# A change to a kernel

A Trainium2 kernel in raw Bass. Each change is traced through the code before it is run; then its result is given, and at the end why.

## The inputs

From the reference program:

~~~python
D_MODEL = 1024
BATCH = 1
SEQ = 1024
DEPTH = 2
GRID_W = 64
CTX_LEN = 256
N_EVEN = (DEPTH + 1) // 2
N_ODD = DEPTH // 2
D_FF = -(-(8 * D_MODEL) // (3 * 256)) * 256
NORM_EPS = 1e-6
D_HY = D_MODEL // 2
HY_ORDER = 2
HY_SHORT = 3
HY_EMB = 33
HY_BANDS = (HY_EMB - 1) // 2
HY_FILTER_ORDER = 64
HY_FAST_DECAY = 0.3
HY_SLOW_DECAY = 1.5
HY_TARGET = 1e-2
MLA_HEADS = 8
MLA_NOPE = 64
MLA_ROPE = 32
MLA_V = 64
MLA_Q_RANK = 384
MLA_KV_RANK = 256
MLA_SCALE = (MLA_NOPE + MLA_ROPE) ** -0.5
ROPE_AXIS = MLA_ROPE // 2
ROPE_BASE = 10000.0
Q_BLOCK = 128
EVEN_IN = (HY_ORDER + 1) * D_HY + MLA_Q_RANK + MLA_KV_RANK + MLA_ROPE
EVEN_MIX = D_HY + MLA_HEADS * MLA_V
D_RNN = 1280
RG_BLOCKS = 10
RG_BW = D_RNN // RG_BLOCKS
RG_CONV = 4
RG_C = 8.0
kernel_name = 'hybrid_hyena_mla_rglru_flow_block'
~~~

The reference program's inputs, by name, type and shape:

~~~text
x: float32 [1, 1024, 1024]
c: float32 [1, 1024]
ctx: float32 [1, 256, 1024]
c_ctx: float32 [1024]
ada_w: float32 [2, 1024, 6144]
ada_b: float32 [2, 6144]
norm1_g: float32 [2, 1024]
norm2_g: float32 [2, 1024]
ffn_w_in: float32 [2, 1024, 5632]
ffn_w_out: float32 [2, 2816, 1024]
ev_w_in: float32 [1, 1024, 2208]
hy_short_w: float32 [1, 3, 1536]
hy_short_b: float32 [1, 1536]
hy_w1: float32 [1, 33, 64]
hy_b1: float32 [1, 64]
hy_w2: float32 [1, 64, 64]
hy_b2: float32 [1, 64]
hy_w3: float32 [1, 64, 1024]
hy_freq: float32 [1, 64]
hy_bias: float32 [1, 2, 512]
mla_q_norm_g: float32 [1, 384]
mla_w_uq: float32 [1, 384, 768]
mla_kv_norm_g: float32 [1, 256]
mla_w_ukv: float32 [1, 256, 1024]
mla_qk_g_q: float32 [1, 96]
mla_qk_g_k: float32 [1, 96]
ev_w_out: float32 [1, 1024, 1024]
rg_w_in: float32 [1, 1024, 2560]
rg_conv_w: float32 [1, 4, 1280]
rg_conv_b: float32 [1, 1280]
rg_w_a: float32 [1, 2, 10, 128, 128]
rg_b_a: float32 [1, 2, 1280]
rg_w_x: float32 [1, 2, 10, 128, 128]
rg_b_x: float32 [1, 2, 1280]
rg_lambda: float32 [1, 2, 1280]
rg_w_out: float32 [1, 1280, 1024]
~~~

## The kernel

This version passes the check below. Parts that the changes do not touch are left out, as marked.

~~~python
import math
from contextlib import ExitStack, contextmanager
import numpy as np
import concourse.bass as bass
from concourse import mybir
F32 = mybir.dt.float32
F32R = mybir.dt.float32r
ACT = mybir.ActivationFunctionType
ALU = mybir.AluOpType
AX_X = mybir.AxisListType.X
P = 128
D = 1024
KT = D // P
LAT, CTX = 1024, 256
T = LAT + CTX
NT = T // P
# ... lines 17 to 28 left out
D_RNN = 1280
RT = D_RNN // P
# ... lines 31 to 33 left out
BANK = 512
CHUNKS = {T: [(0, 512), (512, 512), (1024, 256)], LAT: [(0, 512), (512, 512)]}
# ... lines 36 to 64 left out
for _name, _len in (("ident", P), ("ones", P), ("mods", 2 * 96), ("coef", 4 * 32), ("gains", 4 * KT), ("ada_b", 2 * 48),
                    ("hy_w", 12 * 3), ("hy_b", 12), ("mlp", 3), ("cc", 16), ("silu_c", KT * 32), ("pick", 2),
                    ("g_lat", 5), ("rg_w", 40), ("rg_b", 10), ("rg_ba", 40), ("rg_lam", 20), ("rg_sp", 80),
                    ("stat", 16), ("rstd", 16), ("late", 2 * (LATE + BOTH)), ("rows", D // 2)):
    CONSTS[_name] = (_at, _len)
    _at += -(-_len // 8) * 8
assert _at <= SS0
class Phase:
    def __init__(self, name, pairs, uses):
        self.name, self.pairs, self.uses = name, pairs, uses
ROUNDS, KH = 2, KT // 2
TAIL = HT - ROUNDS * KT
# ... lines 77 to 83 stand in the diff
    _p.w0, _p.a0, _p.last = _w, _a, _p is PHASES[-1]
    _w += _p.pairs
    _a += _p.uses
    PH[_p.name] = _p
ALL_PAIRS = _w
class Steps:
    def __init__(self, eng, sem):
        self.eng, self.sem, self.n, self.extra = eng, sem, 0, 0
    def __call__(self, ins, lag=0):
        self.n += 1
# ... lines 94 to 99 left out
    def loop(self, count, per):
        before = self.n
# ... lines 102 to 104 left out
        assert self.n == before + per, (self.n - before, per)
# ... lines 106 to 114 left out
class Kernel:
    def __init__(self, nc, ctx, dram):
        self.nc, self.ctx, self.d, self.placed, self.past = nc, ctx, dram, {}, []
        self.bank = ctx.enter_context(nc.psum_tensor("bank", [P, 8, BANK], F32))
        self.acc = [self.bank[:, 3 * s:3 * s + 3, :].rearrange("p b n -> p (b n)") for s in range(2)]
# ... lines 120 to 127 left out
        self.ident, self.ones, self.mods, self.coef = c["ident"], c["ones"], c["mods"], c["coef"]
        self.gains, self.ada_b, self.cc, self.silu_c = c["gains"], c["ada_b"], c["cc"], c["silu_c"]
# ... lines 130 to 134 left out
        self.split_hi = [self.sem(f"weights_hi{s}") for s in range(2)]
        self.split_lo = [self.sem(f"weights_lo{s}") for s in range(2)]
        self.half_done, self.hi_ready = self.sem("half_done"), self.sem("hi_ready")
        self.acc_full = [self.sem(f"sums_ready{s}") for s in range(2)]
        self.acc_free = [self.sem(f"sums_read{s}") for s in range(2)]
# ... lines 140 to 151 left out
        assert SS0 + 2304 + 2048 <= S0 + WS
# ... lines 153 to 155 left out
        assert X0 + 9664 + NT * ROPE <= H0
# ... lines 157 to 174 left out
        assert SS0 + 12 * CH <= S0 and 2048 + 10 * CH <= CT * T and 14720 + 12 * CH <= 17792
# ... lines 176 to 178 left out
    def at(self, name, word, shape, dt=F32):
# ... lines 180 to 183 left out
    def sem(self, name):
        return self.ctx.enter_context(self.nc.semaphore(name))
# ... lines 186 to 206 left out
def full(use):
    return use + 2
def split_hi(k, e, s, pair, sem, count):
    e.wait_ge(k.w_full[s], pair * 16 + 16)
    e.wait_ge(sem, count)
    e.activation(k.w_hi[s][:, :], k.w[s][:, :], ACT.Copy).then_inc(k.split_hi[s], 1)
def split_lo(k, e, s, pair):
    e.wait_ge(k.split_hi[s], pair + 1)
    e.tensor_tensor(k.w_lo[s][:, :], k.w[s][:, :], k.w_hi[s][:, :].bitcast(F32), ALU.subtract
                    ).then_inc(k.split_lo[s], 1)
def product(k, e, s, out, kt, rhs, tokens, at=0, stride=P, first=True, last=True, ready=None, base=0):
    for kk in range(kt):
# ... lines 219 to 223 left out
        for n, (w, x) in enumerate(passes):
            for c, m in CHUNKS[tokens]:
# ... lines 226 to 229 left out
def first_pair(k, e, pair, use, rhs, tokens, base):
    for s in range(2):
        e.wait_ge(k.split_lo[s], pair + 1)
        e.wait_ge(k.acc_free[s], use + 1)
    for kk, s in FIRST_ORDER:
# ... lines 235 to 245 left out
        if kk == KT - 1:
            mm.then_inc(k.acc_full[s], 1)
def item(k, e, s, pair, use, rhs, tokens, ready=None, base=0):
    e.wait_ge(k.split_lo[s], pair + 1)
    e.wait_ge(k.acc_free[s], use + 1)
    product(k, e, s, k.acc[s], KT, rhs, tokens, ready=ready, base=base).then_inc(k.acc_full[s], 1)
NORM_TILES = [NT, NT, NT, LAT // P]
SPARE_FIRST, SPARE_AHEAD, SPARE_BEHIND = 36, 20, 10
def spare(k, e, count, bank=0):
    for _ in range(count):
        e.matmul(k.bank[:, bank, 0:P], k.ones[:, :], k.ident[:, :], start=True, stop=True)
def spare_ahead(k, e, ph):
    e.wait_ge(k.acc_free[0], ph.a0 + ph.uses + 1)
    spare(k, e, SPARE_AHEAD)
class Norm:
# ... lines 261 to 264 left out
        self.chunks = CHUNKS[self.tokens]
# ... lines 266 to 329 left out
    def copy_spread(self, k, e):
        for c, (c0, m) in enumerate(self.chunks):
            e.wait_ge(k.bc_full, self.bcs + c + 1)
            e.activation(self.rr[:, c0:c0 + m], k.bank[:, 7 - c % 2, 0:m], ACT.Copy).then_inc(k.rr_ready, 1)
# ... lines 334 to 340 left out
ADA_FIRST = 2 * KT
ADA_EARLY = 48 - ADA_FIRST
EARLY_BUFS = 4
EARLY_COLUMN_STEPS = 6
class Stream:
    def __init__(self, k):
# ... lines 347 to 349 left out
        self.sums, self.read, self.columns = (k.sem(f"ada_{n}") for n in ("sums", "read", "columns"))
# ... lines 351 to 361 left out
    def products(self, k, e, n):
# ... lines 363 to 365 left out
        if n >= 2:
            e.wait_ge(self.read, n - 1)
        for half in range(2):
# ... lines 369 to 373 left out
    def turn(self, k, e, n):
        e.wait_ge(self.read, n + 1)
        e.matmul(self.turned(k, n), self.row[n % 2][:, :], k.c["pick"][:, :], start=True, stop=True).then_inc(self.columns, 1)
    def copy(self, k, e, n):
# ... lines 378 to 380 left out
        e.activation(self.row[n % 2][:, :], self.sums_of(k, n), ACT.Copy).then_inc(self.read, 1)
# ... lines 382 to 390 left out
    def first_columns(self, k, e, steps):
        part = k.mods[:, :].rearrange("p (m w) -> p m w", w=2)[:, 0:ADA_FIRST, :]
        bias = k.ada_b[:, 0:ADA_FIRST].unsqueeze(2).to_broadcast([P, ADA_FIRST, 2])
        steps(e.tensor_tensor(part, part, bias, ALU.add))
        self.scales(k, e, steps, 0)
    def early_columns(self, k, e, steps):
# ... lines 397 to 399 left out
        bias = k.ada_b[:, ADA_FIRST:48].unsqueeze(2).to_broadcast([P, ADA_EARLY, 2])
# ... lines 401 to 407 left out
        for who, first, count in ((0, 0, LATE), (1, LATE, BOTH)):
# ... lines 409 to 411 left out
        for n, who, at in ((2, 0, 0), (2, 1, 0), (3, 0, 24)):
# ... lines 413 to 480 left out
def prologue(k):
# ... lines 482 to 505 left out
    w0 = PH["ev_in"].w0
    STATS_BEHIND, SPREAD_BEHIND = 9, 12
    with nc.Block() as block:
        @block.sync
        def _(e):
# ... lines 511 to 516 left out
            e.dma_start(k.cc[:, :], d["cc"]).then_inc(vectors_landed, 16)
            e.dma_start(lam[:, :], d["rg_lam"]).then_inc(vectors_landed, 16)
            e.dma_start(k.c["pick"][:, :], d["pick"]).then_inc(vectors_landed, 16)
            e.dma_start(k.ones[:, :], d["ones"]).then_inc(ones_landed, 16)
# ... lines 521 to 529 left out
        def _(e):
            for s in range(2):
                e.sem_inc(k.acc_free[s], 1)
                e.sem_inc(k.acc_full[s], 1)
# ... lines 534 to 597 left out
        def _(e):
            e.wait_ge(vectors_landed, 48)
            e.wait_ge(padded, 1)
            e.activation(k.silu_c[:, :].rearrange("p (k w) -> p k w", w=32)[:, :, 0:2],
                         k.cc[:, :].rearrange("p (k w) -> p k w", w=2), ACT.Silu).then_inc(silu_ready, 1)
# ... lines 603 to 629 left out
            e.activation(k.mods[:, 0:2 * ADA_FIRST], k.bank[:, 3, 0:2 * ADA_FIRST], ACT.Copy).then_inc(mods_read, 1)
# ... lines 631 to 641 left out
FILTER_PASSES = [(order, half) for order in range(2) for half in range(2)]
# ... lines 643 to 653 left out
        at = [(b, kk) for kk in range(4, KT)] + [(b + 1, kk) for kk in (3, 4)]
        for m in range(tiles):
            events[at[m]].append(("tile", p, m))
        at = [(b + 2, kk) for kk in range(2, KT)] + [(b + 3, kk) for kk in (1, 2, 3)]
# ... lines 658 to 661 left out
def even_in(k):
# ... lines 663 to 683 left out
    w0, a0 = ph.w0, ph.a0
# ... lines 685 to 702 left out
    with nc.Block() as block:
# ... lines 704 to 717 left out
        def _(e):
            def filter_inputs(p):
                order, half = FILTER_PASSES[p]
                cols = slice(order * D_HY + half * CH, order * D_HY + (half + 1) * CH)
                e.dma_start(win[:, :, :], d["window"][:, :, half * CH:(half + 1) * CH]).then_inc(pass_landed, 16)
# ... lines 723 to 740 left out
        def _(e):
            def tile(i):
                s, pair = i % 2, i // 2
                e.wait_ge(k.split_lo[s], w0 + pair + 1)
                e.wait_ge(k.acc_free[s], a0 + pair + 1)
                for kk in range(KT):
# ... lines 747 to 751 left out
                    if kk == KT - 1:
                        mm.then_inc(k.acc_full[s], 1)
# ... lines 754 to 793 left out
        def _(e):
            def copy_spectrum(p, g):
                order, half = FILTER_PASSES[p]
# ... lines 797 to 802 left out
                e.activation(out, k.bank[:, 7, :].rearrange("p (n c) -> p n c", n=2), ACT.Copy).then_inc(spec_read, 1)
# ... lines 804 to 808 left out
            for i in range(ITEMS):
# ... lines 810 to 814 left out
                e.wait_ge(k.acc_full[s], full(a0 + pair))
                if i < CONV:
                    e.wait_ge(uc_free, i + 1)
                    e.activation(uc[:, s, :], k.acc[s][:, 0:T], ACT.Identity, scale=taps[:, i, 1:2],
                                 bias=k.hy_b[:, i:i + 1]).then_inc(centre, 1)
                elif i < CONV + LT:
# ... lines 821 to 825 left out
                    e.activation(lat[:, i - CONV, :], k.acc[s][:, 0:T], ACT.Copy).then_inc(k.acc_free[s], 1)
                else:
                    e.activation(rope[0:ROPE, :], k.acc[s][0:ROPE, 0:T], ACT.Copy).then_inc(k.acc_free[s], 1)
                for kk in range(KT if 1 <= i < ITEMS - 1 else 0):
                    for kind, *which in EVENTS[i + 1, kk]:
                        if kind == "spread":
                            q, = which
                            e.wait_ge(c_spread, q + 1)
                            e.activation(c_row[:, q, :], k.bank[:, 6, :], ACT.Copy).then_inc(c_copied, 1)
# ... lines 835 to 837 left out
        def _(e):
# ... lines 839 to 870 left out
            for i in range(ITEMS):
# ... lines 872 to 874 left out
                if i < CONV:
                    e.wait_ge(centre, i + 1)
                    n = 0
                    for a, b in ((0, LAT), (LAT, T)):
                        for tap, lo, hi, sh in ((0, a + 1, b, -1), (2, a, b - 1, 1)):
# ... lines 880 to 885 left out
                            else:
                                ins.then_inc(k.acc_free[s], 1)
                    e.wait_ge(k.acc_free[s], a0 + pair + 2)
# ... lines 889 to 915 left out
def projections_hi(k, e):
    for kk in range(3):
        e.wait_ge(k.m_folded, kk + 1)
        e.activation(k.wq_hi[:, kk, :], k.wq[:, kk, :], ACT.Copy).then_inc(k.m_hi, 1)
    for kk in range(2):
        e.wait_ge(k.m_folded, kk + 4)
        e.activation(k.wkv_hi[:, kk, :], k.wkv[:, kk, :], ACT.Copy).then_inc(k.m_hi, 1)
# ... lines 923 to 929 left out
def latents(k):
# ... lines 931 to 941 left out
    at = R0 + 8000
# ... lines 943 to 952 left out
    kr_full, kr_sq, kr_ms, kr_sd, kr_read, eps_set = (k.stage_sem("m_kr_" + n) for n in ("full", "sq", "ms", "sd", "read", "eps"))
# ... lines 954 to 974 left out
    with nc.Block() as block:
# ... lines 976 to 1036 left out
        def _(e):
# ... lines 1038 to 1041 left out
            def queries_out(t):
                e.wait_ge(trq_full, t + 1)
                e.activation(tokens(qT, t), turned(t % 2, 0), ACT.Copy, scale=gain[0:QD, 0:1]).then_inc(q_out, 1)
            def keys_out(t):
                e.wait_ge(trk_full, t + 1)
                e.activation(tokens(kT, t), turned(t % 2, 1), ACT.Copy, scale=gain[0:QD, 1:2]).then_inc(k_out, 1)
            def high(t):
                cols = slice(t * P, (t + 1) * P)
                e.activation(lat_hi[:, 0:LT, cols], lat[:, :, cols], ACT.Copy).then_inc(hi_done, 1)
# ... lines 1051 to 1059 left out
            e.activation(kr_st[:, 0:NT], kr_st[:, 0:NT], ACT.Sqrt, scale=1.0 / ROPE, bias=eps).then_inc(kr_sd, 1)
            e.wait_ge(sin_landed, 32)
            for t in range(NT):
                s = t % 2
                e.wait_ge(sums, t + 1)
                e.activation(st[:, 2:3], k.bank[:, 4 * s, 384:385], ACT.Sqrt, scale=1.0 / Q_RANK, bias=eps).then_inc(ms, 1)
                e.activation(st[:, 3:4], k.bank[:, 4 * s, 386:387], ACT.Sqrt, scale=1.0 / KV_RANK, bias=eps).then_inc(sd, 1)
# ... lines 1067 to 1073 left out
                e.activation(v[:, t, :].rearrange("p (b h c) -> p b h c", b=2, c=VD), kvps(s)[:, :, :, NOPE:],
                             ACT.Copy, scale=st[:, 5:6]).then_inc(banks_read, 1)
                e.wait_ge(hss, t * 2 + 2)
                e.activation(ss[:, 0:16], ss[:, 0:16], ACT.Sqrt, scale=1.0 / NOPE, bias=eps).then_inc(hsd, 1)
                e.activation(ss[:, 16:24], ss[:, 16:24], ACT.Sqrt, scale=1.0 / ROPE, bias=eps).then_inc(hsd, 1)
# ... lines 1079 to 1148 left out
def attention(k):
# ... lines 1150 to 1155 left out
    acc = k.at("a_psum", R0 + 5120, [P, 2, 2, BANK])
# ... lines 1157 to 1183 left out
    def slots(own_row, unit, sums, row, context, turn=None):
# ... lines 1185 to 1209 left out
    with nc.Block() as block:
# ... lines 1211 to 1244 left out
        def _(e):
# ... lines 1246 to 1291 left out
            def context(h):
                u = h * UNITS + 20
                e.wait_ge(slot_read, unit_slot[u + 1] + 1)
                out = free_slot(ctx_slot[h])
                for n in range(2):
                    probs = pT[:, (u + n) % DEPTH, 0:CTX]
                    e.matmul(out[0:64, 0:CTX], v[:, 8 + n, h * VD:(h + 1) * VD], probs, start=(n == 0), stop=(n == 1))
                    mm = e.matmul(out[64:128, 0:CTX], k.ones[:, 0:64], probs, start=(n == 0), stop=(n == 1))
                mm.then_inc(slot_full, 1)
# ... lines 1301 to 1342 left out
        def _(e):
            def maximum(h, j):
                e.wait_ge(s_full, h * NT + j + 1)
                e.reduce_max(mx[:, h % 2, j:j + 1], score_sums(h, j)[:, 0:T if j < 8 else CTX], AX_X).then_inc(mx_done, 1)
# ... lines 1347 to 1438 left out
        def _(e):
# ... lines 1440 to 1455 left out
            def context(h):
                slot = ctx_slot[h]
                e.wait_ge(slot_full, slot + 1)
                if h:
                    e.wait_ge(ctx_done, h)
                e.activation(ctx_raw[:, :], k.bank[:, slot_bank(slot), 0:CTX], ACT.Copy).then_inc(slot_read, 1)
# ... lines 1462 to 1468 left out
            ones = k.ones[96:97, :].unsqueeze(1).to_broadcast([1, NT, P])
# ... lines 1470 to 1477 left out
def out_pass(k, e, s, kk, w, x, first=False, last=False, chunks=CHUNKS[T]):
    for c, m in chunks:
        mm = e.matmul(k.acc[s][:, c:c + m], w[s][:, kk * P:(kk + 1) * P], x[kk][:, c:c + m], start=first, stop=last)
# ... lines 1481 to 1536 left out
def hyena(k):
    nc, d = k.nc, k.d
    CH = D_HY // 2
    z, gate, spec, tf, xh, zt = k.hy_z, k.hy_gate, k.hy_spec, k.hy_tf, k.hy_xh, k.hy_zt
# ... lines 1541 to 1574 left out
    with nc.Block() as block:
# ... lines 1576 to 1666 left out
        def _(e):
            for order in range(2):
# ... lines 1669 to 1676 left out
                for h in range(2):
# ... lines 1678 to 1680 left out
                    if order and not h:
                        e.wait_ge(sp_read, spectrum(1, "lat", 1, NL - 1) + 1)
                        for kk in EV_ORDER[0:4]:
                            e.activation(k.ev_hi[kk][:, :], attT[:, kk - CT, :], ACT.Copy).then_inc(k.ev_z_hi, 1)
                e.wait_ge(z_ready, 4 * order + 1)
                for c in range(2):
                    for h in range(2):
                        e.wait_ge(yr_full, sums_c(order, h, c) + 1)
                        e.activation(yr_c[h][:, c, :], k.bank[:, SUM_BANK[h][c], 0:384], ACT.Copy).then_inc(yr_read, 1)
            for kk in EV_ORDER[4:6]:
                e.activation(k.ev_hi[kk][:, 0:LAT], z[:, kk, 0:LAT], ACT.Copy).then_inc(k.ev_z_hi, 1)
# ... lines 1692 to 1694 left out
            for kk in EV_ORDER[4:6]:
                e.activation(k.ev_hi[kk][:, LAT:T], z[:, kk, LAT:T], ACT.Copy).then_inc(k.ev_z_ctx, 1)
        @block.vector
        def _(e):
# ... lines 1699 to 1772 left out
            def gated(order, part, h, src):
                t0, n = (0, LAT) if part == "lat" else (LAT, CTX)
# ... lines 1775 to 1780 left out
            for order in range(2):
# ... lines 1782 to 1786 left out
                for pos in range(NL):
                    read = product_terms(order, "lat", 0, pos)
                e.wait_ge(sp_read, read)
# ... lines 1790 to 1793 left out
                for pos in range(NL):
                    read = product_terms(order, "lat", 1, pos)
                e.wait_ge(sp_read, read)
                e.wait_ge(spec_in, 32 + 32 * order)
                for pos in range(2):
                    for h in range(2):
                        read = product_terms(order, "ctx", h, pos)
                e.wait_ge(sp_read, read)
# ... lines 1802 to 1829 left out
def add_branch(k, e, s, m, gate, old, tokens):
# ... lines 1831 to 1833 left out
    ins.then_inc(k.acc_free[s], 1)
def square_tile(k, e, s, m, use, base, sq, tokens):
    e.wait_ge(k.acc_free[s], use + 2)
# ... lines 1837 to 1849 left out
def even_out(k):
    nc, d, ph = k.nc, k.d, PH["ev_out"]
    w0, a0 = ph.w0, ph.a0
# ... lines 1853 to 1859 left out
    with nc.Block() as block:
# ... lines 1861 to 1871 left out
        def _(e):
# ... lines 1873 to 1876 left out
            def low(s, kk):
# ... lines 1878 to 1880 left out
                if n == KT - 1:
                    mm.then_inc(k.acc_full[s], 1)
# ... lines 1883 to 1907 left out
        def _(e):
            for kk in EV_ORDER[6:8]:
                e.activation(k.ev_hi[kk][:, :], source(kk), ACT.Copy).then_inc(k.ev_z_hi, 1)
# ... lines 1911 to 1917 left out
        def _(e):
# ... lines 1919 to 1922 left out
            for i in range(ph.pairs):
                for s in range(2):
# ... lines 1925 to 1927 left out
                    e.wait_ge(k.acc_full[s], full(i + a0))
# ... lines 1929 to 1947 left out
        self.half = h = self.tokens // 2
# ... lines 1949 to 1961 left out
        at = R0 + room + 3 * WS
# ... lines 1963 to 1985 left out
def ffn_by_seven(k, layer):
    nc, d, ph = k.nc, k.d, PH[f"ffn{layer}"]
    w0, a0, last = ph.w0, ph.a0, ph.last
    base = k.sqs
    f = Seven(k, layer)
    N, H, KH = f.tokens, f.half, f.kh
# ... lines 1992 to 1994 left out
    PLAIN = 2
# ... lines 1996 to 2012 left out
    half = KT // 2
    sem = lambda name: (k.sem if last else k.stage_sem)(f"f{layer}_{name}")
# ... lines 2015 to 2019 left out
    head, gate, mix = sem("head_copied"), sem("gate_silu"), sem("mixed")
# ... lines 2021 to 2036 left out
    PARTNERS = ROUNDS * KH
# ... lines 2038 to 2074 left out
    with nc.Block() as block:
        @block.sync
        def _(e):
# ... lines 2078 to 2087 left out
            def store(n, h):
                e.wait_ge(mix, 7 * n + (HID1, HID2)[h])
                src = f.c21 if h == 0 else keep if 0 < n <= 2 * PARTNERS and n % 2 else f.c22
                e.dma_start(d["hid"][PLAIN + n, :, h * H:(h + 1) * H].rearrange("p (b n) -> p b n", b=f.banks), src[:, :, :]
                            ).then_inc(hid_stored, 16)
            def store_sum(g, src, which):
                e.dma_start(d["sums"][g, which, :, 0:H].rearrange("p (b n) -> p b n", b=f.banks), src[:, :, :]).then_inc(t_stored, 16)
# ... lines 2095 to 2099 left out
            def load_block(r, j):
                t0 = PLAIN + first_of(r, 0)
# ... lines 2102 to 2234 left out
        def _(e):
            def store_y(c, fresh, n, name, m, h, sem, count):
                src = {"sg": f.sg, "c21": f.c21, "c22": f.c22, "u": f.u}[name]
                place = d["y"][c, :, m, h * H:(h + 1) * H].rearrange("p (b n) -> p b n", b=f.banks)
                e.wait_ge(sem, count)
                if fresh:
                    e.dma_start(place, src[:, :, :]).then_inc(y_out[name], 16)
                else:
                    e.wait_ge(y_out[name], 16 * n)
                    e.dma_start(place, src[:, :, :], accum_op=ALU.add).then_inc(y_out[name], 16)
# ... lines 2245 to 2264 left out
        def _(e):
# ... lines 2266 to 2277 left out
            def plain_ahead():
                for s in range(2):
                    e.wait_ge(k.split_lo[s], w0 + 1)
                    e.wait_ge(k.acc_free[s], a0 + 1)
# ... lines 2282 to 2316 left out
            def pair(n, first=False):
                for j in range(7):
# ... lines 2319 to 2333 left out
                    if not first:
                        if j == 0:
                            e.wait_ge(gate, of(n, 2, -1))
# ... lines 2337 to 2355 left out
            def out_ahead(r, o):
                for j in range(4):
# ... lines 2358 to 2360 left out
                    elif r:
                        waited = ((gate, behind_gate(r - 1, KH - 1) + 1), (gate, behind_gate(r - 1, KH - 1) + 2), (gate, behind_gate(r, 0)),
                                  (mix, ahead_mix(r, 0)))[j]
                    else:
                        waited = ((gate, 2 * LAST + 1), (mix, 7 * LAST + C21), (mix, 7 * LAST + C21), (mix, 7 * LAST + C12))[j]
                    e.wait_ge(*waited)
                    out_product(r, o, j)
            def out_behind(r, o):
                for j in range(4, 7):
                    if o:
                        e.wait_ge(gate, behind_gate(r, o - 1) + j - 3)
# ... lines 2372 to 2387 left out
            for m in range(KT):
                s = m % 2
                e.wait_ge(k.split_lo[s], out_pair + m // 2 + 1)
                e.wait_ge(k.acc_free[s], a0 + m // 2 + 1)
                if m < 2:
                    e.wait_ge(gate, behind_gate(ROUNDS, 0) - 1 + m)
                product(k, e, s, k.acc[s], TAIL, rhs, N, ready=hid_lo_done if m == 0 else None).then_inc(k.acc_full[s], 1)
# ... lines 2395 to 2397 left out
        def _(e):
# ... lines 2399 to 2415 left out
            def t_hi(j, kk):
                e.wait_ge(t_sum, {T3: KH, T2: KH, T1: 3 * KH, T4: 3 * KH}[j] + kk + 1)
                if j == T3:
                    for p, a, b in segments(1):
                        ins = e.activation(f.q_hi[j][:, kk, a - H:b - H], f.q_raw[j][:, kk, a - H:b - H], ACT.Identity,
                                           bias=col(step_bias, p, kk))
# ... lines 2422 to 2424 left out
            def weights_hi(n, j, first=False):
# ... lines 2426 to 2433 left out
                e.activation(f.s_hi[j][:, :], f.s_raw[j], ACT.Copy).then_inc(s_hi_done, 1)
            def copy_head(n, first=False):
# ... lines 2436 to 2440 left out
                e.activation(f.u[:, :, :], f.bank(k, 0), ACT.Copy).then_inc(head, 1)
            def silu_one(n, first=False):
# ... lines 2443 to 2447 left out
                e.activation(f.sg[:, :, :], f.bank(k, 0), ACT.Silu).then_inc(gate, 1)
            def silu_two(n):
                e.wait_ge(mix, of(n, 7, C12))
                e.activation(f.sg[:, :, :], f.sg[:, :, :], ACT.Silu).then_inc(gate, 1)
# ... lines 2452 to 2456 left out
            def hidden_hi(g):
                e.wait_ge(hid_in[g], 16)
                for t in range(HG):
                    e.activation(hid_hi[g][:, t, 0:N], hid_raw[g][:, t, 0:N], ACT.Copy).then_inc(hid_hi_done, 1)
            def block_high(r, j):
                e.wait_ge(block_in[j % 4], block_count(r, j))
                e.activation(f.q_hi[j][:, :, :], f.q_raw[j][:, :, :], ACT.Copy).then_inc(block_hi, 1)
            def slot_hi(r, o, j):
# ... lines 2465 to 2471 left out
                e.activation(f.s_hi[j][:, :], slot_raw(o, j), ACT.Copy).then_inc(s_hi_done, 1)
            def out_head(r, o):
# ... lines 2474 to 2477 left out
                e.activation(f.sg[:, :, :], f.bank(k, 0), ACT.Copy).then_inc(head, 1)
            def out_copy(r, o, n):
# ... lines 2480 to 2484 left out
                e.activation(to[:, :, :], f.bank(k, n), ACT.Copy).then_inc(gate, 1)
# ... lines 2486 to 2528 left out
            for r in range(ROUNDS):
# ... lines 2530 to 2539 left out
                for o in range(KH):
# ... lines 2541 to 2543 left out
                    if not fresh and o + 1 == KH:
                        for s in range(2):
                            e.wait_ge(s_hi_done, behind(r, KH))
                            e.sem_inc(k.split_hi[s], ALL)
# ... lines 2548 to 2562 left out
            for m in range(KT):
# ... lines 2564 to 2566 left out
                if last:
                    e.wait_ge(k.acc_free[s], use + 2)
# ... lines 2569 to 2574 left out
        def _(e):
# ... lines 2576 to 2590 left out
            def scale(r):
                if r == KH:
                    e.wait_ge(k.x_stored, 16 * KT * (layer + 1))
                for h in range(2):
# ... lines 2595 to 2598 left out
                    for p, a, b in pieces:
                        if r == 0:
                            e.wait_ge(k.rr_ready, norm.bcs + 1 + min(a // BANK, len(norm.chunks) - 1))
# ... lines 2602 to 2678 left out
            def left_hidden(n, first=False):
# ... lines 2680 to 2684 left out
                e.wait_ge(gate, of(n, 2, 1))
# ... lines 2686 to 2690 left out
            def right_hidden(n, out=None):
                e.wait_ge(gate, of(n, 2, 2))
# ... lines 2693 to 2916 left out
            for m in range(KT):
                s, use = m % 2, a0 + m // 2
# ... lines 2919 to 2930 left out
                e.wait_ge(k.acc_full[s], full(use))
# ... lines 2932 to 2936 left out
def rg_lru(k):
    nc, d, ph = k.nc, k.d, PH["rg_in"]
    w0, a0 = ph.w0, ph.a0
    norm = Norm(k, 2)
    y = k.at("y", X0, [P, RT, LAT])
    a = k.at("rg_a", R0, [P, 2, T])
    th = k.at("rg_th", R0 + 2 * T, [P, 2, T])
    rg = k.at("rg_g", R0 + 4 * T, [P, 4, T])
    xc = k.at("rg_xc", R0 + 8 * T, [P, T])
    gw = k.at("rg_gw", R0 + 9 * T, [P, 4, P])
    gw_hi = k.at("rg_gw_hi", R0 + 9 * T + 4 * P, [P, 4, P], F32R)
    gw_lo = k.at("rg_gw_lo", R0 + 9 * T + 8 * P, [P, 4, P], F32R)
    assert 9 * T + 12 * P <= END - R0
    xc_hi, xc_lo = k.at("rg_xc_hi", R0 + 7 * T, [P, T], F32R), k.at("rg_xc_lo", SS0, [P, T], F32R)
    xc_hi_done, xc_lo_done, gw_hi_done, gw_lo_done = (k.sem("r_" + n) for n in ("xc_hi", "xc_lo", "gw_hi", "gw_lo"))
# ... lines 2952 to 2957 stand in the diff
    exp_scale = k.rg_sp[:, 0:20].rearrange("p (n g) -> p n g", g=2)
    tanh_scale = k.rg_sp[:, 60:80].rearrange("p (n g) -> p n g", g=2)
    ph_out = PH["rg_out"]
    w1, a1, base, half = ph_out.w0, ph_out.a0, k.sqs, RT // 2
    x_in, cleared, y_hi_done, y_lo_done = k.sem("ro_x_in"), k.sem("ro_cleared"), k.sem("ro_y_hi"), k.sem("ro_y_ready")
    y_hi = k.at("y_hi", H0, [P, RT, LAT], F32R)
    y_lo = k.at("y_lo", H0 + RT * LAT, [P, RT, LAT], F32R)
    x_first = k.at("x_first", R0 + 8 * T, [P, 1, LAT])
    x_rest = k.at("x_rest", R0, [P, KT - 1, LAT])
# ... lines 2967 to 2973 stand in the diff
    with nc.Block() as block:
        @block.sync
        def _(e):
            e.dma_start(d["x_kept"], k.x[:, :, 0:LAT]).then_inc(kept, 16)
            k.clear_past(e)
            e.dma_start(gw[:, :, :], d["rg_gw"][0]).then_inc(gw_in, 16)
            with e.Fori(0, RT - 1) as i:
                load_next(k, e, i + w0)
                e.wait_ge(gw_lo_done, i + 1)
                e.dma_start(gw[:, :, :], d["rg_gw"][i + 1]).then_inc(gw_in, 16)
            load_next(k, e, w0 + RT - 1)
            e.wait_ge(kept, 16)
            load_next(k, e, w1)
            e.wait_ge(gated, RT)
            e.dma_start(x_first[:, :, :], d["x_kept"][:, 0:1, :]).then_inc(x_in, 16)
            load_next(k, e, w1 + 1)
            e.wait_ge(x_in, 16)
            e.wait_ge(y_done, RT + 1)
            e.dma_start(x_rest[:, 0:1, :], d["x_kept"][:, 1:2, :]).then_inc(x_in, 16)
            e.wait_ge(x_in, 32)
            e.dma_start(x_rest[:, 1:, :], d["x_kept"][:, 2:, :]).then_inc(x_in, 16)
            with e.Fori(0, ph_out.pairs - 2) as i:
                load_next(k, e, i + (w1 + 2))
            e.wait_ge(x_in, 48)
        @block.gpsimd
        def _(e):
            def halve(h, pair, hi, lo):
                e.wait_ge(k.w_full[h], pair * 16 + 16)
# ... lines 3002 to 3013 stand in the diff
            sum_squares(k, e, cleared, base, sq, LAT)
# ... lines 3015 to 3038 stand in the diff
                w, at = weights[t][b // half][part], b % half * P
                for c, n in CHUNKS[LAT]:
                    mm = e.matmul(k.acc[t][:, c:c + n], w[:, at:at + P], x[:, b, c:c + n], start=first, stop=last)
                return mm
            def high(t, b):
                e.wait_ge(y_hi_done, b + 1)
                one(t, b, 0, y_hi, first=(b == 0))
                one(t, b, 1, y_hi)
            def low(t, b):
                e.wait_ge(y_lo_done, b + 1)
                return one(t, b, 0, y_lo, last=(b == RT - 1))
            for t in range(2):
                e.wait_ge(k.acc_free[t], a1 + 1)
                for b in range(RT - 1):
                    if b % half == 0:
                        e.wait_ge(k.split_lo[b // half], w1 + t + 1)
                    high(t, b)
            for t in range(2):
                for b in range(half):
# ... lines 3058 to 3060 left out
            for t in range(2):
                for b in range(half, RT - 1):
                    low(t, b)
                high(t, RT - 1)
                low(t, RT - 1).then_inc(k.acc_full[t], 1)
            with e.Fori(0, KT // 2 - 1) as i:
                for s in range(2):
                    for h in range(2):
                        e.wait_ge(k.split_lo[h], i * 2 + (w1 + 2 + s + 1))
                        if h == 0:
                            e.wait_ge(k.acc_free[s], i + (a1 + 2))
                        rhs = lambda kk: (y_hi[:, h * half + kk, :], y_lo[:, h * half + kk, :])
                        product(k, e, h, k.acc[s], half, rhs, LAT, first=(h == 0), last=(h == 1)
                                ).then_inc(k.acc_full[s] if h else k.half_done, 1)
            spare_ahead(k, e, ph_out)
        @block.scalar
        def _(e):
            split_hi(k, e, 1, w0, k.acc_full[1], a0 + 1)
            norm.scalar(k, e)
# ... lines 3080 to 3107 stand in the diff
                    e.activation(a[:, dr, :], rg[:, 2 * dr, :], ACT.Exp, scale=exp_scale[:, i, dr:dr + 1]).then_inc(acts, 1)
                    e.activation(th[:, dr, :], rg[:, 2 * dr, :], ACT.Tanh, scale=tanh_scale[:, i, dr:dr + 1]).then_inc(acts, 1)
                e.wait_ge(acts, i * 4 + 4)
# ... lines 3111 to 3124 stand in the diff
            e.wait_ge(y_done, RT + 1)
            e.wait_ge(y_hi_done, RT - 1)
            e.activation(y_hi[:, RT - 1, :], y[:, RT - 1, :], ACT.Copy).then_inc(y_hi_done, 1)
            split_hi(k, e, 0, w1 + 2, k.half_done, 1)
            split_hi(k, e, 1, w1 + 2, k.acc_full[0], full(a1))
            for t in range(KT):
                s, use = t % 2, a1 + t // 2
                if t >= 2:
                    split_hi(k, e, 0, w1 + t + 1, k.half_done, t)
                    if t < KT - 1:
                        split_hi(k, e, 1, w1 + t + 1, k.acc_full[s], full(use))
# ... lines 3136 to 3138 left out
        def _(e):
# ... lines 3140 to 3142 left out
            def convolution(i):
                e.wait_ge(centre, i + 1)
                n = 0
                for tap, sh in ((0, -2), (1, -1), (3, 1)):
                    for lo0, hi0 in ((0, LAT), (LAT, T)):
                        lo, hi = lo0 + max(0, -sh), hi0 - max(0, sh)
                        ins = e.scalar_tensor_tensor(out=xc[:, lo:hi], in0=k.acc[0][:, lo + sh:hi + sh],
                                                     scalar=taps[:, i, tap:tap + 1], in1=xc[:, lo:hi],
                                                     op0=ALU.mult, op1=ALU.add)
                        n += 1
                        if n < 6:
                            steps(ins, 1)
# ... lines 3155 to 3161 stand in the diff
                e.tensor_tensor(y_lo[:, b, :], y[:, b, :], y_hi[:, b, :].bitcast(F32), ALU.subtract).then_inc(y_lo_done, 1)
            def block_of(i, more):
                e.wait_ge(sig, i + 1)
                for dr in range(2):
                    steps(e.tensor_tensor(rg[:, 2 * dr + 1, :], rg[:, 2 * dr + 1, :], xc[:, :], ALU.mult), 1 - dr)
                e.sem_inc(gated, 1)
                if not more:
                    for b in range(EARLY_LOW):
                        low_half(b)
                for dr in range(2):
                    e.wait_ge(decay, i * 2 + (dr + 1))
                    e.scalar_tensor_tensor(out=th[:, dr, :], in0=rg[:, 2 * dr, :], scalar=1.0, in1=th[:, dr, :],
# ... lines 3174 to 3176 left out
                for dr in range(2):
                    e.wait_ge(root, i * 2 + (dr + 1))
                    steps(e.tensor_tensor(th[:, dr, :], th[:, dr, :], rg[:, 2 * dr + 1, :], ALU.mult), 1 - dr)
# ... lines 3180 to 3191 left out
            def halves(i):
                e.wait_ge(gw_hi_done, i + 1)
                e.tensor_tensor(gw_lo[:, :, :], gw[:, :, :], gw_hi[:, :, :].bitcast(F32), ALU.subtract).then_inc(gw_lo_done, 1)
                e.wait_ge(xc_hi_done, i + 1)
                e.tensor_tensor(xc_lo[:, :], xc[:, :], xc_hi[:, :].bitcast(F32), ALU.subtract).then_inc(xc_lo_done, 1)
# ... lines 3197 to 3199 left out
            with steps.loop(RT - 1, 14) as i:
                block_of(i, True)
            block_of(RT - 1, False)
            for b in range(EARLY_LOW, RT):
                low_half(b)
            split_lo(k, e, 0, w1 + 2)
            split_lo(k, e, 1, w1 + 2)
            for t in range(KT):
                s, use = t % 2, a1 + t // 2
                if t >= 2:
                    split_lo(k, e, 0, w1 + t + 1)
                    if t < KT - 1:
                        split_lo(k, e, 1, w1 + t + 1)
                e.wait_ge(x_in, min(16 * (t + 1), 48))
                e.wait_ge(k.acc_full[s], full(use))
                e.scalar_tensor_tensor(out=k.x[:, t, 0:LAT], in0=k.acc[s][:, 0:LAT], scalar=rows[:, t, 0:1], in1=old(t),
                                       op0=ALU.mult, op1=ALU.add).then_inc(k.acc_free[s], 1)
# ... lines 3217 to 3234 left out
def _tables():
    t0, q = np.arange(P)[:, None], np.arange(P)[None, :]
    fwd, inv = [], []
    for r in ORDER_LAT:
        ang = 2.0 * np.pi * (t0 * q / P + r * t0 / N_LAT)
# ... lines 3240 to 3248 left out
def _filter_constants():
    zs, wins = [], []
    for length, n in ((LAT, N_LAT), (CTX, N_CTX)):
# ... lines 3252 to 3256 left out
        half = length // 2
        dist = np.abs(kk - half) / np.float32(max(half, 1))
# ... lines 3259 to 3262 left out
def _rope_tables():
# ... lines 3264 to 3266 left out
    cos, sin = np.ones((T, ROPE), np.float32), np.zeros((T, ROPE), np.float32)
# ... lines 3268 to 3275 left out
    kk, mm = w.shape
# ... lines 3277 to 3280 left out
    first = HT - 3 - ROUNDS * KT
# ... lines 3282 to 3292 left out
def layout(inp):
# ... lines 3294 to 3297 left out
    o["cc"] = np.ascontiguousarray(np.stack([a["c"][0], a["c_ctx"]], -1).reshape(KT, P, 2).transpose(1, 0, 2).reshape(P, 16))
# ... lines 3299 to 3364 left out
~~~

## The check

Each version is built for the chip and then run in the instruction-level simulator with its race detector on. The run must end, and the outputs must be finite and agree with the reference within bounds. A version can fail by a data race, a semaphore race, a deadlock, NaN or inf, wrong values, a read of memory that it has not written, or a refusal by the build. The simulator fills memory that was never written with NaN and refuses most reads of bytes that still belong to an earlier tile.

## Change 1, to the kernel above

~~~diff
--- before.py
+++ after.py
@@ -77,7 +77,7 @@
 FFN_ITEMS = ROUNDS * (KH + KH // 2)
 FFN_PAIRS = HT + FFN_ITEMS + KH
 PHASES = [Phase("ev_in", 9, 9), Phase("ev_out", 4, 4), Phase("ffn0", FFN_PAIRS, KH),
-          Phase("rg_in", RT, 3 * RT), Phase("rg_out", KT, KT // 2), Phase("ffn1", FFN_PAIRS, KH)]
+          Phase("rg_in", RT, 2 * RT), Phase("rg_out", KT, KT // 2), Phase("ffn1", FFN_PAIRS, KH)]
 PH = {}
 _w = _a = 0
 for _p in PHASES:
@@ -2952,6 +2952,12 @@
     centre, conv, gw_in, steps_sem = k.sem("r_centre"), k.sem("r_conv"), k.sem("r_gw"), k.sem("r_steps")
     decay, root, v_ready, y_done, gelu_done = (k.sem("r_" + n) for n in ("decay", "root", "v", "y", "gelu"))
     mixed = k.sem("r_mixed")
+    third = k.bank[:, 6:8, :].rearrange("p b n -> p (b n)")
+    sigmoid_ready, part_read = k.sem("r_sigmoid_ready"), k.sem("r_part_read")
+    third_full, third_free = k.sem("r_third_full"), k.sem("r_third_free")
+    bias_now, bias_ready = k.cc[:, 4:8], k.sem("r_bias_ready")
+    LATENT = [(0, 0, BANK), (BANK, BANK, BANK)]
+    context = lambda g: [(LAT, LAT + g % 2 * CTX, CTX)]
     acts, sig, gated, kept = k.sem("r_acts"), k.sem("r_sigmoids"), k.sem("r_gated"), k.sem("r_x_kept")
     taps = k.rg_w[:, :].rearrange("p (m t) -> p m t", t=4)
     bias = k.rg_ba[:, :].rearrange("p (n g) -> p n g", g=4)
@@ -2967,7 +2973,7 @@
     sq = k.at("sq_rg", R0 + KT * LAT, [P, 2, LAT])
     wb_hi = k.at("wb_hi", SS0, [P, 2, half * P], F32R)
     wb_lo = k.at("wb_lo", R0 + 9 * T, [P, 2, half * P], F32R)
-    assert 2 * half * P <= T and w1 == w0 + RT and a1 == a0 + 3 * RT
+    assert 2 * half * P <= T and w1 == w0 + RT and a1 == a0 + 2 * RT
     rows = gate_rows(k, 1, 2)
     EARLY_LOW = 2
     old = lambda t: x_first[:, 0, :] if t == 0 else x_rest[:, t - 1, :]
@@ -3002,12 +3008,13 @@
                 e.tensor_copy(hi, k.w[h][:, 0:half * P]).then_inc(k.split_hi[h], 1)
                 e.wait_ge(k.split_hi[h], pair + 1)
                 e.tensor_tensor(lo, k.w[h][:, 0:half * P], hi.bitcast(F32), ALU.subtract).then_inc(k.split_lo[h], 1)
-            e.wait_ge(k.acc_full[1], full((RT - 1) * 3 + a0))
+            e.wait_ge(k.acc_full[1], full((RT - 1) * 2 + a0))
             halve(1, w1, k.w_hi[1][:, 0:half * P], k.w_lo[1][:, 0:half * P])
             for b in range(RT - 1):
                 e.wait_ge(y_done, b + 2)
                 e.tensor_copy(y_hi[:, b, :], y[:, b, :]).then_inc(y_hi_done, 1)
             e.wait_ge(k.acc_free[1], a1 + 1)
+            e.wait_ge(third_free, 2 * RT)
             for h in range(2):
                 halve(h, w1 + 1, wb_hi[:, h, :], wb_lo[:, h, :])
             e.wait_ge(k.acc_full[1], full(a1))
@@ -3015,24 +3022,34 @@
         @block.tensor
         def _(e):
             norm.tensor(k, e)
-            def gate_products(i):
+            def gate(i, g, out, chunks):
+                for p, (w, x) in enumerate(((gw_hi, xc_hi), (gw_lo, xc_hi), (gw_hi, xc_lo))):
+                    if p == 2 and g == 0:
+                        e.wait_ge(xc_lo_done, i + 1)
+                    for c, at, n in chunks:
+                        mm = e.matmul(out[:, at:at + n], w[:, g, :], x[:, c:c + n], start=(p == 0), stop=(p == 2))
+                return mm
+            def gates_beside(i, s, g):
+                e.wait_ge(k.acc_free[s], i * 2 + (a0 + 2))
+                gate(i, g, k.acc[s], LATENT)
+                gate(i, 2 * s, k.acc[s], context(2 * s))
+                gate(i, 2 * s + 1, k.acc[s], context(2 * s + 1)).then_inc(k.acc_full[s], 1)
+            def gate_products(i, first):
                 e.wait_ge(gw_lo_done, i + 1)
                 e.wait_ge(xc_hi_done, i + 1)
-                for g in range(4):
-                    s = g % 2
-                    e.wait_ge(k.acc_free[s], i * 3 + (a0 + 2 + g // 2))
-                    for p, (w, x) in enumerate(((gw_hi, xc_hi), (gw_lo, xc_hi), (gw_hi, xc_lo))):
-                        if p == 2 and g == 0:
-                            e.wait_ge(xc_lo_done, i + 1)
-                        for c, n in CHUNKS[T]:
-                            mm = e.matmul(k.acc[s][:, c:c + n], w[:, g, :], x[:, c:c + n], start=(p == 0), stop=(p == 2))
-                    mm.then_inc(k.acc_full[s], 1)
+                if not first:
+                    e.wait_ge(third_free, i * 2)
+                gate(i, 0, third, LATENT).then_inc(third_full, 1)
+                gates_beside(i, 0, 1)
+                gates_beside(i, 1, 2)
+                e.wait_ge(third_free, i * 2 + 1)
+                gate(i, 3, third, LATENT).then_inc(third_full, 1)
             first_pair(k, e, w0, a0, k.rhs_h, (T, LAT), norm.h_base)
-            gate_products(0)
+            gate_products(0, True)
             with e.Fori(0, RT - 1) as b:
-                item(k, e, 0, b + (w0 + 1), b * 3 + (a0 + 3), k.rhs_h, T)
-                item(k, e, 1, b + (w0 + 1), b * 3 + (a0 + 3), k.rhs_h, LAT)
-                gate_products(b + 1)
+                item(k, e, 0, b + (w0 + 1), b * 2 + (a0 + 2), k.rhs_h, T)
+                item(k, e, 1, b + (w0 + 1), b * 2 + (a0 + 2), k.rhs_h, LAT)
+                gate_products(b + 1, False)
             weights = (((k.w_hi[0], k.w_lo[0]), (k.w_hi[1], k.w_lo[1])),
                        ((wb_hi[:, 0, :], wb_lo[:, 0, :]), (wb_hi[:, 1, :], wb_lo[:, 1, :])))
             def one(t, b, part, x, first=False, last=False):
@@ -3080,28 +3097,42 @@
             e.wait_ge(kept, 16)
             e.sem_inc(y_done, 1)
             e.sem_inc(mixed, 1)
-            def branches(i):
-                e.wait_ge(k.acc_full[0], full(i * 3 + a0))
+            def branches(i, first):
+                e.wait_ge(k.acc_full[0], full(i * 2 + a0))
                 e.activation(xc[:, :], k.acc[0][:, 0:T], ACT.Identity, scale=taps[:, i, 2:3],
                              bias=k.rg_b[:, bass.ds(i, 1)]).then_inc(centre, 1)
-                split_hi(k, e, 0, i + (w0 + 1), k.acc_full[0], full(i * 3 + a0))
+                split_hi(k, e, 0, i + (w0 + 1), k.acc_full[0], full(i * 2 + a0))
                 e.wait_ge(gw_in, i * 16 + 16)
-                e.wait_ge(k.acc_full[1], i * 3 + (a0 + 1))
+                if not first:
+                    e.wait_ge(third_full, i * 2)
                 e.activation(gw_hi[:, :, :], gw[:, :, :], ACT.Copy).then_inc(gw_hi_done, 1)
                 e.wait_ge(conv, i + 1)
                 e.activation(xc_hi[:, :], xc[:, :], ACT.Copy).then_inc(xc_hi_done, 1)
                 e.activation(k.cc[:, 0:1], k.ones[:, 0:1], ACT.Gelu_apprx_tanh).then_inc(gelu_done, 1)
-                e.wait_ge(k.acc_full[1], full(i * 3 + a0))
+                e.wait_ge(k.acc_full[1], full(i * 2 + a0))
                 e.activation(y[:, i, :], k.acc[1][:, 0:LAT], ACT.Gelu_apprx_tanh).then_inc(k.acc_free[1], 1)
+                e.activation(bias_now, bias[:, i, :], ACT.Copy).then_inc(bias_ready, 1)
+                e.activation(k.cc[:, 1:2], k.ones[:, 0:1], ACT.Sigmoid).then_inc(sigmoid_ready, 1)
             def gates(i, more):
                 e.wait_ge(mixed, i + 1)
-                for g in range(4):
-                    s = g % 2
-                    e.wait_ge(k.acc_full[s], full(i * 3 + (a0 + 1 + g // 2)))
-                    e.activation(rg[:, g, :], k.acc[s][:, 0:T], ACT.Sigmoid, bias=bias[:, i, g:g + 1]
-                                 ).then_inc(k.acc_free[s], 1)
+                def read(g, src, t0, n):
+                    return e.activation(rg[:, g, t0:t0 + n], src, ACT.Sigmoid, bias=bias_now[:, g:g + 1])
+                def read_beside(s, g):
+                    e.wait_ge(k.acc_full[s], full(i * 2 + (a0 + 1)))
+                    read(g, k.acc[s][:, 0:LAT], 0, LAT).then_inc(part_read, 1)
+                    read(2 * s, k.acc[s][:, LAT:LAT + CTX], LAT, CTX).then_inc(part_read, 1)
+                    read(2 * s + 1, k.acc[s][:, LAT + CTX:LAT + 2 * CTX], LAT, CTX).then_inc(k.acc_free[s], 1)
+                e.wait_ge(bias_ready, i + 1)
+                e.wait_ge(third_full, i * 2 + 1)
+                read(0, third, 0, LAT).then_inc(third_free, 1)
+                read_beside(0, 1)
+                read_beside(1, 2)
+                e.wait_ge(third_full, i * 2 + 2)
+                read(3, third, 0, LAT).then_inc(third_free, 1)
                 for s in range(2):
-                    e.wait_ge(k.acc_free[s], i * 3 + (a0 + 4))
+                    e.wait_ge(k.acc_free[s], i * 2 + (a0 + 3))
+                e.wait_ge(third_free, i * 2 + 2)
+                e.wait_ge(part_read, i * 4 + 4)
                 e.sem_inc(sig, 1)
                 e.wait_ge(y_done, i + 1)
                 for dr in range(2):
@@ -3111,14 +3142,14 @@
                 for dr in range(2):
                     e.activation(rg[:, 2 * dr, :], a[:, dr, :], ACT.Square).then_inc(decay, 1)
                 if more:
-                    split_hi(k, e, 1, i + (w0 + 1), k.acc_full[1], i * 3 + (a0 + 4))
+                    split_hi(k, e, 1, i + (w0 + 1), k.acc_full[1], i * 2 + (a0 + 3))
                 for dr in range(2):
                     e.wait_ge(v_ready, i * 2 + (dr + 1))
                     e.activation(th[:, dr, :], th[:, dr, :], ACT.Sqrt).then_inc(root, 1)
                 if more:
                     e.wait_ge(gated, i + 1)
-                    branches(i + 1)
-            branches(0)
+                    branches(i + 1, False)
+            branches(0, True)
             with e.Fori(0, RT - 1) as i:
                 gates(i, True)
             gates(RT - 1, False)
@@ -3155,7 +3186,7 @@
                         else:
                             ins.then_inc(k.acc_free[0], 1)
                 steps.settle()
-                e.wait_ge(k.acc_free[0], i * 3 + (a0 + 2))
+                e.wait_ge(k.acc_free[0], i * 2 + (a0 + 2))
                 e.sem_inc(conv, 1)
             def low_half(b):
                 e.wait_ge(y_hi_done, b + 1)
~~~

### Trace

1. Hunks in order.
 - PHASES and the assert: `rg_in` uses go 3*RT to 2*RT; later `a0` bases shift.
 - New names: `third` (PSUM banks 6-7), five semaphores, `bias_now` = `k.cc[:, 4:8]`, `LATENT`, `context`.
 - GpSimd: the acc_full[1] count changes, and a wait on `third_free` 2*RT is added.
 - Tensor: four gates use acc[0], acc[1] and `third`, in 8 pieces.
 - Scalar: counts, a new gate on `gw_hi`, the bias copy, a dummy Sigmoid into `cc[:, 1:2]`, 8 Sigmoid reads.
 - Vector: acc_free[0] count in `convolution`.

2. Shapes. acc[0] is banks 0-2, acc[1] banks 3-5, 1536 words each; `third` is 1024 words. `LATENT` fills two banks with 512-word pieces, one bank each. `context(g)` reads x columns 1024..1279 and writes at 1024 (even g) or 1280 (odd g), both in the third bank of acc[s], ending at 1536. No matmul crosses a bank.

3. Do two groups in bank 2 damage each other? Gate 0's context runs its three passes to the end before gate 1's context issues `start=(p == 0)`. The Trainium skill's PSUM page says a first matmul clears bits over the whole bank and leaves unwritten data readable. Gate 0's finished 256 words therefore survive; nothing adds to them afterwards. The same holds in bank 5 for gates 2 and 3.

4. Count of acc_free, starting at 1 in the prologue. Entering rg_in it is a0+1. Block 0: the last conv instruction (s=0) or Gelu (s=1) gives a0+2; `gates_beside` waits for i*2+a0+2 = a0+2. The `read(2 * s + 1, ...)` gives a0+3; `item` with use a0+2 waits for a0+3. Block 5: waits a0+12, then a0+13. Block 9: a0+20, end a0+21 = a1+1 with a1 = a0+20. `convolution` waits a0+2 for block 0, after its own last increment. Consistent.

5. Count of acc_full: branch product i is `full(i*2+a0)` = a0+2i+2, gates a0+2i+3. Scalar waits `full(i*2+a0)` and `full(i*2+(a0+1))`; `split_hi(1)` waits a0+2i+3, after both uses. GpSimd waits full(18+a0), the last branch product that reads w_hi[1]. The rg_out base a1 begins after 20 uses. Correct.

6. `third`: third_full reaches 2i+1 after gate 0 and 2i+2 after gate 3. Scalar reads after each and raises third_free to 2i+1, 2i+2. PE waits third_free 2i for blocks 1 to 9, and 2i+1 before gate 3. Block 0 skips the first wait because nothing was read. Block 9 ends at 20 = 2*RT, GpSimd's target.

7. Is `third` used by the norm? `copy_spread` reads `k.bank[:, 7 - c % 2, 0:m]`, banks 7 and 6, on Scalar. Gate 0 of block 0 waits `xc_hi_done` 1, raised by a Scalar activation issued after `norm.scalar`. The skill calls ScalarE's queue strict FIFO, so the spread reads precede it. The norm's other bank use is left out; the PE part precedes in queue, and the Vector part stands before `gw_lo` if it comes at the head as on the other engines, which is unseen.

8. The removed wait `k.acc_full[1], i*3 + (a0 + 1)` kept `gw_hi` until the former gates had finished. Its replacement is third_full 2i: gate 3 of block i-1, the last product in PE order, and matmuls complete in order per the skill. It covers gw_hi, gw_lo and xc_lo readers alike.

9. Overlay: rg begins at R0+4T, so rg[:, 3] is R0+7T, exactly `xc_hi`. Does `read_beside(1, 2)` overwrite xc_hi while gate 3 still runs? It writes rg[:, 3, 1024:1280]. Its third piece follows acc_full[1], raised by the last context product, so context columns have no later reader; gate 3 reads xc_hi columns 0..1023 only. Columns 0..1023 of rg[:, 3] are written after third_full 2i+2. Vector's subtract of xc_hi finished before `xc_lo_done`, which PE awaited in gate 0. The overlap is disjoint at each moment.

10. Overlay at the end: wb_hi lies on xc_lo (SS0) and wb_lo on gw, gw_hi, gw_lo. Gate 3 of block 9 might read these after acc_free[1] reaches a1+1. `e.wait_ge(third_free, 2 * RT)` stands before those `halve` calls and closes it.

11. Each rg value: gate 0 latent from third, context acc[0] at 1024; gate 1 latent acc[0], context at 1280; gate 2 latent acc[1], context at 1024; gate 3 latent third, context acc[1] at 1280. All 4x1280 columns are written, with bias column g. Vector is released by `sig`, after acc_free (2), third_free (2) and part_read (4i+4): eight reads, all eight awaited.

12. PE overwrites acc[0] in the next item after acc_free only, raised by the third read of three. Can the two part reads still run? They stand earlier in ScalarE's strict FIFO queue; the increment comes from the later instruction's completion. The skill has no explicit ScalarE completion-order statement beyond FIFO, so a small doubt remains for acc[0]; for acc[1], split_hi[1] follows the part_read wait and split_lo[1] gates the item.

13. bias_now: written from `bias[:, i, :]` each block, read after `bias_ready` i+1. Block i+1's copy follows block i's eight completions, so its overwrite is ordered. Of cc, the printed lines show the DMA, the prologue Silu and the dummy Gelu at column 0; columns 1 and 4..7 have no printed later reader. Left-out users cannot be judged. `sigmoid_ready` is never awaited; column 1 has no printed later reader, and its rewrites, like column 0's, follow block i's eight completions too.

14. Deadlock? PE runs gate 0, gates 1 and 2, then needs third_free 2i+1. Scalar issues Gelu and the bias copy, then waits `mixed` i+1, which for i=0 is seeded and otherwise is raised from Vector's former block (its line is left out, unchanged); then third_full 2i+1 and the read. No wait on gate 3 precedes that read. Item 0 of block i+1 needs reads of block i, which depend on nothing newer. No cycle.

15. Operands: ScalarE reads fp32 PSUM and writes SBUF; the rearranged `third` has acc's form. Reads spanning more than one bank occur already with `k.acc[0][:, 0:T]`. Five more semaphores are opened with `k.sem`; the total is not printed, so it cannot be held against the limit.

16. No fault follows from the printed lines. The riskiest access is the early write of rg[:, 3, LAT:T] over xc_hi while gate 3 runs; `gate(i, 3, third, LATENT)` confines that product to other columns. Residual risk lies in left-out users of cc, the semaphore total, and acc[0]'s release by the last read. The version is expected to pass.

Verdict before the run: it passes the check (chance of passing: 83 in 100).

### Result

The version passed the check. It also gave the right result on a Trainium2 chip.

## Why change 1 passed

A near version failed with a data race:

~~~text
PsumBankConflict: PSUM bank conflict (core 0): Activation READ(bank) and the earlier PE WRITE(bank) both use PSUM bank 5, partitions 0-31, and nothing orders them: the earlier instruction is PE instruction #9897 and engine Activation is only synchronized with PE instructions through #9879.
Prior Instruction I-17164 :  PE Matmult out=[dt.float32@bank_set+2560:[[4096, 128], [1, 256]]] in=[dt.float32r@rg_xc_lo_16768_set+1024:[[1280, 128], [1, 256]], dt.float32r@rg_gw_hi_16765_set+256:[[512, 128], [1, 128]]] start_tensor_calc=False stop_tensor_calc=True tile_size=(128, 128) tile_position=(0, 0)  update:S[sums_ready1]++1
[cut]
~~~

From that version to this one (the hunks that bear on the fault; one other is left out):

~~~diff
--- before.py
+++ after.py
@@ -2953,9 +2953,10 @@
     decay, root, v_ready, y_done, gelu_done = (k.sem("r_" + n) for n in ("decay", "root", "v", "y", "gelu"))
     mixed = k.sem("r_mixed")
-    third = k.bank.rearrange("p b n -> p (b n)")[:, 8 * BANK - T:]
-    sigmoid_ready = k.sem("r_sigmoid_ready")
+    third = k.bank[:, 6:8, :].rearrange("p b n -> p (b n)")
+    sigmoid_ready, part_read = k.sem("r_sigmoid_ready"), k.sem("r_part_read")
     third_full, third_free = k.sem("r_third_full"), k.sem("r_third_free")
-    THIRD_CHUNKS = [(0, CTX), (CTX, BANK), (CTX + BANK, BANK)]
-    assert 8 * BANK - T >= 5 * BANK + T - 2 * BANK
+    bias_now, bias_ready = k.cc[:, 4:8], k.sem("r_bias_ready")
+    LATENT = [(0, 0, BANK), (BANK, BANK, BANK)]
+    context = lambda g: [(LAT, LAT + g % 2 * CTX, CTX)]
     acts, sig, gated, kept = k.sem("r_acts"), k.sem("r_sigmoids"), k.sem("r_gated"), k.sem("r_x_kept")
     taps = k.rg_w[:, :].rearrange("p (m t) -> p m t", t=4)
@@ -3025,7 +3027,12 @@
                     if p == 2 and g == 0:
                         e.wait_ge(xc_lo_done, i + 1)
-                    for c, n in chunks:
-                        mm = e.matmul(out[:, c:c + n], w[:, g, :], x[:, c:c + n], start=(p == 0), stop=(p == 2))
+                    for c, at, n in chunks:
+                        mm = e.matmul(out[:, at:at + n], w[:, g, :], x[:, c:c + n], start=(p == 0), stop=(p == 2))
                 return mm
+            def gates_beside(i, s, g):
+                e.wait_ge(k.acc_free[s], i * 2 + (a0 + 2))
+                gate(i, g, k.acc[s], LATENT)
+                gate(i, 2 * s, k.acc[s], context(2 * s))
+                gate(i, 2 * s + 1, k.acc[s], context(2 * s + 1)).then_inc(k.acc_full[s], 1)
             def gate_products(i, first):
                 e.wait_ge(gw_lo_done, i + 1)
@@ -3033,10 +3040,9 @@
                 if not first:
                     e.wait_ge(third_free, i * 2)
-                gate(i, 0, third, THIRD_CHUNKS).then_inc(third_full, 1)
-                for s in range(2):
-                    e.wait_ge(k.acc_free[s], i * 2 + (a0 + 2))
-                    gate(i, 1 + s, k.acc[s], CHUNKS[T]).then_inc(k.acc_full[s], 1)
+                gate(i, 0, third, LATENT).then_inc(third_full, 1)
+                gates_beside(i, 0, 1)
+                gates_beside(i, 1, 2)
                 e.wait_ge(third_free, i * 2 + 1)
-                gate(i, 3, third, THIRD_CHUNKS).then_inc(third_full, 1)
+                gate(i, 3, third, LATENT).then_inc(third_full, 1)
             first_pair(k, e, w0, a0, k.rhs_h, (T, LAT), norm.h_base)
             gate_products(0, True)
@@ -3106,18 +3112,26 @@
                 e.wait_ge(k.acc_full[1], full(i * 2 + a0))
                 e.activation(y[:, i, :], k.acc[1][:, 0:LAT], ACT.Gelu_apprx_tanh).then_inc(k.acc_free[1], 1)
+                e.activation(bias_now, bias[:, i, :], ACT.Copy).then_inc(bias_ready, 1)
                 e.activation(k.cc[:, 1:2], k.ones[:, 0:1], ACT.Sigmoid).then_inc(sigmoid_ready, 1)
             def gates(i, more):
                 e.wait_ge(mixed, i + 1)
+                def read(g, src, t0, n):
+                    return e.activation(rg[:, g, t0:t0 + n], src, ACT.Sigmoid, bias=bias_now[:, g:g + 1])
+                def read_beside(s, g):
+                    e.wait_ge(k.acc_full[s], full(i * 2 + (a0 + 1)))
+                    read(g, k.acc[s][:, 0:LAT], 0, LAT).then_inc(part_read, 1)
+                    read(2 * s, k.acc[s][:, LAT:LAT + CTX], LAT, CTX).then_inc(part_read, 1)
+                    read(2 * s + 1, k.acc[s][:, LAT + CTX:LAT + 2 * CTX], LAT, CTX).then_inc(k.acc_free[s], 1)
+                e.wait_ge(bias_ready, i + 1)
                 e.wait_ge(third_full, i * 2 + 1)
-                e.activation(rg[:, 0, :], third, ACT.Sigmoid, bias=bias[:, i, 0:1]).then_inc(third_free, 1)
-                for s in range(2):
-                    e.wait_ge(k.acc_full[s], full(i * 2 + (a0 + 1)))
-                    e.activation(rg[:, 1 + s, :], k.acc[s][:, 0:T], ACT.Sigmoid, bias=bias[:, i, 1 + s:2 + s]
-                                 ).then_inc(k.acc_free[s], 1)
+                read(0, third, 0, LAT).then_inc(third_free, 1)
+                read_beside(0, 1)
+                read_beside(1, 2)
                 e.wait_ge(third_full, i * 2 + 2)
-                e.activation(rg[:, 3, :], third, ACT.Sigmoid, bias=bias[:, i, 3:4]).then_inc(third_free, 1)
+                read(3, third, 0, LAT).then_inc(third_free, 1)
                 for s in range(2):
                     e.wait_ge(k.acc_free[s], i * 2 + (a0 + 3))
                 e.wait_ge(third_free, i * 2 + 2)
+                e.wait_ge(part_read, i * 4 + 4)
                 e.sem_inc(sig, 1)
                 e.wait_ge(y_done, i + 1)
~~~

The easiest place to break was PSUM bank sharing. In the near version `third = k.bank.rearrange("p b n -> p (b n)")[:, 8 * BANK - T:]` began at word 4096 - 1280 = 2816, inside bank 5 (words 2560 to 3071). `gate(i, 1 + s, k.acc[s], CHUNKS[T])` with s = 1 wrote gate 2's context columns to words 2560 to 2815 of the same bank. The addresses were disjoint but the bank was shared. The message names that write: `bank_set+2560`, `rg_gw_hi` at +256 (gate 2), the stopping pass, `sums_ready1`. The Activation side is cut from the message. In the printed code it can only be gate 0's read of `third`, whose last wait on PE was `third_full` at i*2 + 1: gate 1's read stays in banks 0 to 2, and the reads of gates 2 and 3 wait for counts raised at or after that matmul. The numbers agree: from #9879 to #9897 is 18 instructions, the 9 + 9 matmuls of gates 1 and 2, if the numbers count only matmuls.

The deciding rule is the Trainium skill's: two engines on one bank and quadrant at the same time collide whatever the address; the message applies it too.

Now `third = k.bank[:, 6:8, :]` holds only `LATENT` columns. Contexts go to banks 2 and 5, written before `.then_inc(k.acc_full[s], 1)`, and `read_beside` waits for that count. `third_full` and `third_free` alternate on banks 6 and 7. Scalar reads no bank that PE is filling.

The trace in hindsight. Steps 2 and 6 decided it: `third` is banks 6-7, acc[1] banks 3-5, and third_full/third_free alternate. Steps 4 and 5 recount correctly: 9*2 + 2 gives a0+20, and the end is a0+21 = a1+1. Step 16 put the riskiest access at the overlay of rg[:, 3] on xc_hi; the near run shows the shared bank 5 was the place that had failed, and step 2 covers it.

Steps 7, 13, 14 and 15 rested partly on left-out lines: the norm's other bank use, users of cc, Vector's `mixed` increment, and the semaphore total. The build and the simulator pass settle these for the checker, as they do step 12's doubt about acc[0]; the right result on the chip is one more observation, not an ordering proof.

To carry over. When a change packs another accumulator into PSUM, work out the bank of each tile's first and last word, and check that any two engines touching one bank are ordered even where their addresses are disjoint.
